# A change to a kernel

A Trainium2 kernel in Tile. Each change is traced through the code before it is run; then its result is given, and at the end why.

## The inputs

From the reference program:

~~~python
D_MODEL = 1024
BATCH = 1
SEQ = 1024
DEPTH = 1
DEC_BATCH = 1
DEC_SEQ = 64
PAST_LEN = 128
CHUNK = 64
EPS = 1e-6
ROPE_THETA = 10000.0
N_HEADS_A = 8
N_KV_A = 2
GROUP_A = N_HEADS_A // N_KV_A
HD_A = 64
D_ATT_A = N_HEADS_A * HD_A
D_KV_A = N_KV_A * HD_A
N_IDX_HEADS = 8
D_IDX = 32
D_QIDX = N_IDX_HEADS * D_IDX
IDX_SCALE = (N_IDX_HEADS * D_IDX) ** -0.5
TOPK_MAX = 256
Q_BLOCK = 128
POOL_WINDOWS = (2, 4, 8, 16)
N_POOL_GROUPS = 4
POOL_GROUP = 128
D_POOL = N_POOL_GROUPS * POOL_GROUP
POOL_HIST = 15
N_MEM = 256
N_HEADS_M = 4
HD_M = 128
D_MEM_ATT = N_HEADS_M * HD_M
N_BRANCH = 3
D_FF = -(-(8 * D_MODEL) // (3 * 256)) * 256
IN_WIDTHS = (D_ATT_A, D_KV_A, D_KV_A, D_QIDX, D_IDX, N_IDX_HEADS, D_POOL, D_MEM_ATT, N_BRANCH * D_MODEL)
D_IN = D_ATT_A + 2 * D_KV_A + D_QIDX + D_IDX + N_IDX_HEADS + D_POOL + D_MEM_ATT + N_BRANCH * D_MODEL
kernel_name = 'hybrid_dsa_pool_memory_streaming_step'
_drawn_inputs = setup_inputs
def setup_inputs(seed: int = 0) -> dict:
    key = jax.random.key(seed)
    ks = jax.random.split(key, 32)
    f32 = jnp.float32
    L = DEPTH
    def nrm(k, shape, scale):
        return jax.random.normal(k, shape, f32) * scale
    def gain(k, shape):
        return 1.0 + 0.1 * jax.random.normal(k, shape, f32)
    return {
        'x_prompt': nrm(ks[0], (BATCH, SEQ, D_MODEL), 1.0),
        'x_sample': nrm(ks[1], (DEC_BATCH, DEC_SEQ, D_MODEL), 1.0),
        'mem_prompt': nrm(ks[2], (BATCH, N_MEM, D_MODEL), 1.0),
        'cache_a_k': nrm(ks[3], (L, DEC_BATCH, PAST_LEN, N_KV_A, HD_A), 1.0),
        'cache_a_v': nrm(ks[4], (L, DEC_BATCH, PAST_LEN, N_KV_A, HD_A), 1.0),
        'cache_idx_k': nrm(ks[5], (L, DEC_BATCH, PAST_LEN, D_IDX), 1.0),
        'cache_pool': nrm(ks[6], (L, DEC_BATCH, POOL_HIST, D_POOL), 1.0),
        'cache_mem_k': nrm(ks[7], (L, DEC_BATCH, N_MEM, N_HEADS_M, HD_M), 1.0),
        'cache_mem_v': nrm(ks[8], (L, DEC_BATCH, N_MEM, N_HEADS_M, HD_M), 1.0),
        'g_mix': gain(ks[9], (L, D_MODEL)),
        'w_in': nrm(ks[10], (L, D_MODEL, D_IN), D_MODEL ** -0.5),
        'g_qa': gain(ks[11], (L, HD_A)),
        'g_ka': gain(ks[12], (L, HD_A)),
        'g_kidx': gain(ks[13], (L, D_IDX)),
        'g_qm': gain(ks[14], (L, HD_M)),
        'g_mem': gain(ks[15], (L, D_MODEL)),
        'w_mem_kv': nrm(ks[16], (L, D_MODEL, 2 * D_MEM_ATT), D_MODEL ** -0.5),
        'g_km': gain(ks[17], (L, HD_M)),
        'w_pool': nrm(ks[18], (L, N_POOL_GROUPS, POOL_GROUP, POOL_GROUP), POOL_GROUP ** -0.5),
        's_pool': gain(ks[19], (L, D_POOL)),
        'w_oa': nrm(ks[20], (L, D_ATT_A, D_MODEL), D_ATT_A ** -0.5),
        'w_ob': nrm(ks[21], (L, D_POOL, D_MODEL), D_POOL ** -0.5),
        'w_om': nrm(ks[22], (L, D_MEM_ATT, D_MODEL), D_MEM_ATT ** -0.5),
        'w_out': nrm(ks[23], (L, D_MODEL, D_MODEL), D_MODEL ** -0.5),
        'g_ffn': gain(ks[24], (L, D_MODEL)),
        'w_gate': nrm(ks[25], (L, D_MODEL, D_FF), D_MODEL ** -0.5),
        'w_up': nrm(ks[26], (L, D_MODEL, D_FF), D_MODEL ** -0.5),
        'w_down': nrm(ks[27], (L, D_FF, D_MODEL), D_FF ** -0.5),
    }
def setup_inputs(seed=0):
    import zlib
    import numpy as np
    out = dict(_drawn_inputs(seed))
    spreads = {}
    factors = {'g_qa': 4.926, 'g_qm': 8.0}
    for name, (base, spread) in spreads.items():
        noise = np.random.default_rng([zlib.crc32(name.encode()), seed]).standard_normal(out[name].shape)
        drawn = base * np.exp(spread * noise) if base else spread * noise
        out[name] = jnp.asarray(drawn.astype(out[name].dtype))
    for name, factor in factors.items():
        out[name] = (out[name] * factor).astype(out[name].dtype)
    return out
~~~

## The kernel

This version passes the check below. Parts that the changes do not touch are left out, as marked.

~~~python
from contextlib import ExitStack
import concourse.bass as bass
import concourse.tile as tile
from concourse import mybir
from concourse._compat import with_exitstack
from concourse.masks import make_identity
F32 = mybir.dt.float32
F32R = mybir.dt.float32r
AF = mybir.ActivationFunctionType
OP = mybir.AluOpType
AX = mybir.AxisListType
PSUM = bass.MemoryType.PSUM
DRAM = bass.MemoryType.DRAM
D = 1024
KT = D // 128
SEQ = 1024
DEC = 64
PAST = 128
T = SEQ + DEC
NB = 9
TS = [(b * 128, min(128, T - b * 128)) for b in range(NB)]
# ... lines 22 to 26 left out
HA, HDA = 8, 64
# ... lines 28 to 40 left out
def encoder_step(ctx: ExitStack, tc: tile.TileContext, a: dict, o: list):
    nc = tc.nc
    V, A, G, PE, SP = nc.vector, nc.scalar, nc.gpsimd, nc.tensor, nc.sync
# ... lines 44 to 46 left out
    dram = ctx.enter_context(tc.tile_pool(name="dram", bufs=1, space=DRAM))
# ... lines 48 to 60 left out
        SP.dma_start(dst, bass.AP(tensor=src.tensor, offset=src.offset + off, ap=[[0, 128], [1, n]]))
# ... lines 62 to 80 left out
    def split_tiles():
        return [wl.tile([128, 1024], F32R, name=nm, tag=nm, bufs=2) for nm in ("whi", "wlo")]
    def wblock(src, shape, raw=None, hl_=None):
        n = 1
        for s in shape:
            n *= s
        letters = "abc"[:len(shape)]
        pat = f"p ({' '.join(letters)}) -> p {' '.join(letters)}"
        kw = {l: s for l, s in zip(letters, shape)}
        raw = (raw_tile() if raw is None else raw)[:, :n]
        hi, lo = [t[:, :n] for t in (hl_ or split_tiles())]
        SP.dma_start(raw.rearrange(pat, **kw), src)
        round_hi(hi, raw)
        lo_of(lo, raw, hi)
        return hi.rearrange(pat, **kw), lo.rearrange(pat, **kw)
    last_mm = [None]
    def matmul3(ps, pairs):
        n = len(pairs) * 3
        i = 0
        for lh, ll, rh, rl in pairs:
            for l, r in ((lh, rh), (lh, rl), (ll, rh)):
                last_mm[0] = PE.matmul(ps, l, r, start=i == 0, stop=i == n - 1).ins
                i += 1
# ... lines 104 to 106 left out
    def transpose_split(src, n, hi, lo):
        for g in range(0, KT, 4):
# ... lines 109 to 120 left out
        V.scalar_tensor_tensor(h[:n], xt[:n], r[:n], g[:n], op0=OP.mult, op1=OP.mult)
        return h
    def rope(pool, out, src, n, heads, hd, C, S):
        half = hd // 2
        sz = heads * hd
        t1 = pool.tile([128, 288], F32, name="rope1", tag="rope1", bufs=1)[:n, :sz].rearrange("p (h d) -> p h d", h=heads)
        t2 = pool.tile([128, 288], F32, name="rope2", tag="rope2", bufs=1)[:n, :sz].rearrange("p (h d) -> p h d", h=heads)
        V.tensor_tensor(t1, src, C[:n, None, :].to_broadcast([n, heads, hd]), op=OP.mult)
        V.tensor_tensor(t2[:, :, :half], src[:, :, half:], S[:n, None, :half].to_broadcast([n, heads, half]), op=OP.mult)
        V.tensor_tensor(t2[:, :, half:], src[:, :, :half], S[:n, None, half:].to_broadcast([n, heads, half]), op=OP.mult)
        V.tensor_tensor(out, t1, t2, op=OP.add)
    def token_major(w, b, n_out):
        t0, n = TS[b]
        ps = mm()[:n, :n_out]
        matmul3(ps, [(hh[:, k, t0:t0 + n], hl[:, k, t0:t0 + n], w[0][:, k], w[1][:, k]) for k in range(KT)])
        return ps
    def tm_weights(pool, src, n, bufs=1):
        hi = pool.tile([128, KT, n], F32R, name="tmhi", tag="tmhi", bufs=bufs)
        lo = pool.tile([128, KT, n], F32R, name="tmlo", tag="tmlo", bufs=bufs)
        step = 1024 // n
        for k0 in range(0, KT, step):
            k1 = min(KT, k0 + step)
            raw = wp.tile([128, 1024], F32, name="raw", tag="raw", bufs=3)[:, :(k1 - k0) * n]
            raw = raw.rearrange("p (k j) -> p k j", j=n)
            SP.dma_start(raw, src[:, k0:k1])
            round_hi(hi[:, k0:k1], raw)
            lo_of(lo[:, k0:k1], raw, hi[:, k0:k1])
        return hi, lo
    def chunks_of(n):
        return [(0, n)] if n <= 512 else [(0, n // 2), (n // 2, n // 2)]
    def bank_view(ps, n):
        c = chunks_of(n)
        return ps.rearrange("p (c x) -> p c x", x=512)[:, :len(c), :c[0][1]]
    def as_view(t, n):
        return t.rearrange("p (c x) -> p c x", x=chunks_of(n)[0][1])
    side_m = dram.tile([KT, 2, 128, T], F32, name="side_m")
    side_a = dram.tile([KT, 2, 128, T], F32, name="side_a")
    gate_b = dram.tile([KT, 128, T], F32, name="gate_b")
    q_t = dram.tile([NB, 128, HA, 128], F32, name="q_t")
    q_m = dram.tile([T, 512], F32, name="q_m")
    k_t = dram.tile([128, 2, 2, SEQ + PAST + DEC], F32, name="k_t")
# ... lines 162 to 167 stand in the diff
        return wp.tile([128, 1024], F32, name="raw", tag="raw", bufs=3)
    def head_norm(pool, ps, n, heads, hd, out):
        junk = pool.tile([128, 128], F32, name="hjunk", tag="hjunk", bufs=1)
        ss = pool.tile([128, heads], F32, name="hss", tag="hss", bufs=2)
        for h in range(heads):
            A.activation(junk[:n, :hd], ps[:, h * hd:(h + 1) * hd], AF.Square, accum_out=ss[:n, h:h + 1])
        r = pool.tile([128, heads], F32, name="hr", tag="hr", bufs=2)
        rstd(r[:n], ss[:n], 1.0 / hd)
        pv = ps.rearrange("p (h d) -> p h d", h=heads)
        V.tensor_tensor(out, pv, r[:n, :, None].to_broadcast([n, heads, hd]), op=OP.mult)
    def gate_block(w, xh_, xl_, ps):
        matmul3(ps, [(w[0][:, k], w[1][:, k], xh_[:, k], xl_[:, k]) for k in range(KT)])
    sel_c = tc.tile_pool(name="sel", bufs=1, side="right")
    sel = sel_c.__enter__()
    nkey = [128 * (b + 1) for b in range(8)] + [PAST + DEC]
    score = [sel.tile([128, nkey[b]], F32, name=f"score{b}") for b in range(NB)]
    hpool_c = tc.tile_pool(name="hpool", bufs=1, side="right")
    fil = hpool = hpool_c.__enter__()
    hh = hpool.tile([128, KT, T], F32R, name="hh")
    hl = hpool.tile([128, KT, T], F32R, name="hl")
    def fraw():
        return fil.tile([128, 1024], F32, name="fraw", tag="fraw", bufs=1)
    def fgate(f):
        return wblock(a["w_gates"][f], (KT, 128), fraw())
    def fps(cn):
        return psum[0].tile([128, 512], F32, name="fl", tag="fl", bufs=n_fl[0])[:, :cn]
    def fsig(w, c0, cn):
        ps = fps(cn)
        gate_block(w, hh[:, :, c0:c0 + cn], hl[:, :, c0:c0 + cn], ps)
        sg = fil.tile([128, 384], F32, name="fsg", tag="fsg", bufs=FSG)[:, :cn]
        A.activation(sg, ps, AF.Tanh, scale=0.5)
        return sg
    first = []
    ip_c = tc.tile_pool(name="idx", bufs=1)
    ip = ip_c.__enter__()
    with tc.tile_pool(name="xphase", bufs=1) as xp:
        gmix = xp.tile([128, D], F32, name="gmix")
        for b in range(NB):
            t0, n = TS[b]
            xt = xp.tile([128, D], F32, name="xt", tag="xt", bufs=2) if b % 2 else raw_tile()
            SP.dma_start(xt[:n], xrows(b))
# ... lines 209 to 216 left out
            transpose_split(xt, n, hh[:, :, t0:t0 + n], hl[:, :, t0:t0 + n])
# ... lines 218 to 223 left out
    if True:
# ... lines 225 to 231 left out
        kstack = ip.tile([128, SEQ + PAST + DEC], F32R, name="kstack")
# ... lines 233 to 242 left out
        stack_key(ck, 128, SEQ)
# ... lines 244 to 260 left out
        def idx_trans(b, qr, wv):
            t0, n = TS[b]
            stack_key(qr[:n, 8], n, t0 if b < 8 else SEQ + PAST)
# ... lines 264 to 277 left out
        def idx_scores(b, qt, wv):
            n = TS[b][1]
            nk = nkey[b]
            k0 = 0 if b < 8 else SEQ
# ... lines 282 to 301 left out
    with tc.tile_pool(name="mem", bufs=1) as mp:
# ... lines 303 to 306 left out
        mh = mp.tile([128, KT, 256], F32R, name="mh")
        ml = mp.tile([128, KT, 256], F32R, name="ml")
        for i in range(2):
            xt = raw_tile()
# ... lines 311 to 313 left out
        for c in range(4):
            w = tm_weights(mp, a["w_mem_kv"][c], 256)
            for i in range(2):
                ts = slice(i * 128, (i + 1) * 128)
                ps = mm()[:, :256]
                matmul3(ps, [(mh[:, k, ts], ml[:, k, ts], w[0][:, k], w[1][:, k]) for k in range(KT)])
# ... lines 320 to 322 left out
                if c < 2:
                    head_norm(mp, ps, 128, 2, 128, kv)
                    V.tensor_tensor(kv, kv, gkm[:, None, :].to_broadcast([128, 2, 128]), op=OP.mult)
                    SP.dma_start(o[6][ts, cs], kf)
                    SP.dma_start(mem_k[ts, cs], kf)
                else:
                    A.copy(kf, ps)
                    SP.dma_start(o[7][ts, cs], kf)
                    SP.dma_start(mem_v[ts, cs], kf)
    bp_c = tc.tile_pool(name="bmix", bufs=1)
    bp = bp_c.__enter__()
    bh = bp.tile([128, 4, T], F32R, name="bh")
    bl = bp.tile([128, 4, T], F32R, name="bl")
    if True:
        W0 = 15 + SEQ + 15
# ... lines 338 to 342 left out
        with tc.tile_pool(name="pool", bufs=1) as pp:
            fix = pp.tile([128, 4, 16], F32, name="fix")
            SP.dma_start(fix, bass.AP(tensor=a["fix"].tensor, offset=a["fix"].offset, ap=[[0, 128], [16, 4], [1, 16]]))
            hist = raw_tile()
# ... lines 347 to 352 left out
            pwr = raw_tile()[:, :512]
# ... lines 354 to 356 left out
            def pooled(g, ph, pl):
                for c0, cn in CH:
                    c1 = c0 + cn
                    ps = mm()[:, :cn]
                    matmul3(ps, [(pwh[:, g], pwl[:, g], ph[:, c0:c1], pl[:, c0:c1])])
                    A.activation(bh[:, g, c0:c1], ps, AF.Copy, scale=spool_c[:, g:g + 1])
                    V.scalar_tensor_tensor(bl[:, g, c0:c1], ps, spool_c[:, g:g + 1], bh[:, g, c0:c1].bitcast(F32),
                                           op0=OP.mult, op1=OP.subtract)
            wait = []
            for g, win in enumerate(WINDOWS):
                wts = [pp.tile([128, 1024], F32R, name=nm, tag=nm, bufs=1) for nm in ("uhi", "ulo")]
                wh, wlo = wblock(a["w_ub"][g], (KT, 128), None, wts)
                e = pp.tile([128, E_], F32, name="e", tag="e", bufs=1)
                V.memset(e[:, 0:15], 0.0)
                G.tensor_scalar(e[:, 15 + SEQ:W0], hc[:, g], 1.0, 1.0, op0=OP.mult, op1=OP.mult)
                for c0, cn in CH:
                    ps = mm()
                    gate_block((wh, wlo), hh[:, :, c0:c0 + cn], hl[:, :, c0:c0 + cn], ps[:, :cn])
                    m = min(cn, SEQ - c0)
# ... lines 376 to 381 left out
                PE.transpose(ps[:15, 0:128], e[:, SEQ:SEQ + 15], ident)
# ... lines 383 to 395 left out
                ph = phl.tile([128, T], F32R, name="ph", tag="ph", bufs=1)
                pl = phl.tile([128, T], F32R, name="pl", tag="pl", bufs=1)
                for d0, d1, s0 in ((0, SEQ, 15), (SEQ, T, W0)):
# ... lines 399 to 402 left out
    with tc.tile_pool(name="qm", bufs=1) as tp:
# ... lines 404 to 414 left out
    with tc.tile_pool(name="qa", bufs=1) as qp:
# ... lines 416 to 469 left out
        vc = raw_tile()[:, :128]
        SP.dma_start(vc, a["cache_a_v"])
        keep_v(vc.rearrange("p (k d) -> p k d", k=2), 128, SEQ)
        kc = raw_tile()[:, :128]
        SP.dma_start(kc, a["cache_a_k"])
        last = (key_split(kc.rearrange("p (k d) -> p k d", k=2), 128), 128, keys_to(SEQ, 128))
        tables("g_ka")
        w = tm_weights(qp, a["w_kv"], 256)
        for b in range(NB):
            t0, n = TS[b]
            ps = token_major(w, b, 256)
            kn = qp.tile([128, 4, HDA], F32, name="qn", tag="qn", bufs=2)[:, :2]
            head_norm(qp, ps[:, :128], n, 2, HDA, kn[:n])
            kr = qp.tile([128, 4, HDA], F32, name="qr", tag="qr", bufs=2)
            rope(qp, kr[:n, :2], kn[:n], n, 2, HDA, cosa[:, b], sina[:, b])
            A.copy(kr[:n, 2:].rearrange("p h d -> p (h d)"), ps[:, 128:])
            kf = kr[:n, :2].rearrange("p h d -> p (h d)")
            vf = kr[:n, 2:].rearrange("p h d -> p (h d)")
            SP.dma_start(o[2][t0:t0 + n] if b < 8 else o[8], kf)
            SP.dma_start(o[3][t0:t0 + n] if b < 8 else o[9], vf)
            kd = key_split(kr[:n, :2], n)
            four_t(*last)
            c0 = t0 if b < 8 else SEQ + PAST
            keep_v(kr[:n, 2:], n, c0)
            last = (kd, n, keys_to(c0, n))
        four_t(*last)
    def fill_gate(base, dst, f0=0, f1=KT):
        for f in range(f0, f1):
            w = fgate(base + f)
            for c0, cn in CH:
                A.dma_start(dst[f, :, c0:c0 + cn], fsig(w, c0, cn))
    def fill_ob():
        for f in range(KT):
            if f % 2 == 0:
                ow = wblock(a["w_ob"][f:f + 2].rearrange("f p k j -> p f k j"), (2, 4, 128), fraw())
            for c0, cn in CH:
                c1 = c0 + cn
                pt = fil.tile([128, 384], F32, name="fpt", tag="fpt", bufs=3)[:, :cn]
                SP.dma_start(pt, gate_b[f, :, c0:c1])
                ps = fps(cn)
                matmul3(ps, [(ow[0][:, f % 2, k], ow[1][:, f % 2, k], bh[:, k, c0:c1], bl[:, k, c0:c1]) for k in range(4)])
                V.scalar_tensor_tensor(pt, pt, 1.0, ps, op0=OP.add, op1=OP.mult)
                SP.dma_start(side_m[f, 1, :, c0:c1], pt)
    om_w = {}
    def merge_bufs(src, f, c0, c1):
        t = gp.tile([128, 2, 384], F32, name="gt", tag="gt", bufs=4)[:, :, :c1 - c0]
# ... lines 516 to 529 stand in the diff
    for c0, cn in CH:
        for f, w in enumerate(first):
            A.dma_start(gate_b[f, :, c0:c0 + cn], fsig(w, c0, cn))
    fill_gate(8, gate_b, 2, 8)
    fill_gate(16, side_m[:, 0], 0, 8)
    fill_ob()
    MS = 128 ** -0.5
    if True:
        moh, mol = bh, bl
        gp_c = tc.tile_pool(name="gp", bufs=1)
        gp = gp_c.__enter__()
        with tc.tile_pool(name="matw", bufs=1) as mp:
            def mem_softmax(ps, n):
                pv = ps[:n].rearrange("p (h m) -> p h m", h=2)
                mx = mp.tile([128, 2], F32, name="mx", tag="mx", bufs=3)[:n]
                V.tensor_reduce(mx, pv, axis=AX.X, op=OP.max)
                V.tensor_scalar(mx, mx, -MS, None, op0=OP.mult)
                ex = mp.tile([128, 2, 256], F32, name="ex", tag="ex", bufs=2)[:n]
                sm = mp.tile([128, 2], F32, name="sm", tag="sm", bufs=3)[:n]
                for h in range(2):
                    A.activation(ex[:, h], pv[:, h], AF.Exp, bias=mx[:, h:h + 1], scale=MS, accum_out=sm[:, h:h + 1])
                V.reciprocal(sm, sm)
                for h in range(2):
                    G.tensor_scalar(ex[:, h], ex[:, h], sm[:, h:h + 1], 0.5, op0=OP.mult, op1=OP.mult)
                return ex
            def probs_t(ex, n):
                pt = mm()
                for j in range(4):
                    PE.transpose(pt[:, j * 128:j * 128 + n], ex[:, j // 2, (j % 2) * 128:(j % 2) * 128 + 128], ident[:n, :n])
                return pt.rearrange("p (j t) -> p j t", j=4)[:, :, :n]
            def mem_tiles(ksrc, vsrc, half):
                cs = slice(half * 256, half * 256 + 256)
                kc = raw_tile()[:, :512].rearrange("p (i c) -> p i c", i=2)
                SP.dma_start(kc, ksrc[:, cs].rearrange("(i p) c -> p i c", p=128))
                vc = raw_tile()[:, :512].rearrange("p (i c) -> p i c", i=2)
                SP.dma_start(vc, vsrc[:, cs].rearrange("(i p) c -> p i c", p=128))
                pt = mm()
                for h in range(2):
                    for i in range(2):
                        PE.transpose(pt[:, h * 256 + i * 128:h * 256 + i * 128 + 128], kc[:, i, h * 128:(h + 1) * 128], ident)
                return pt, vc
            def queries(t0, n, half):
                qn = mp.tile([128, 256], F32, name="qn", tag="qn", bufs=2)[:n]
                SP.dma_start(qn, q_m[t0:t0 + n, half * 256:half * 256 + 256])
                ps = mm()
# ... lines 575 to 580 stand in the diff
            def gates_between(lag=2):
                while gates and (not lag or (KT * 3 - len(gates)) * 11 // 12 <= len(steps) - 1):
                    f, (c0, cn) = gates.pop(0)
                    if c0 == 0:
                        gate_w[:] = fgate(f)
                    with tc.issue_after(steps[max(0, len(steps) - 1 - lag)]):
                        A.dma_start(side_a[f, 0, :, c0:c0 + cn], fsig(gate_w, c0, cn))
            for half in range(2):
                hs2 = slice(2 * half, 2 * half + 2)
                pt, vc = mem_tiles(mem_k, mem_v, half)
                kh = mp.tile([128, 512], F32R, name="kh", tag="kh", bufs=1)
                kl = mp.tile([128, 512], F32R, name="kl", tag="kl", bufs=1)
                A.copy(kh, pt)
                lo_of(kl, pt, kh)
                vh = mp.tile([128, 2, 256], F32R, name="vh", tag="vh", bufs=1)
                vl = mp.tile([128, 2, 256], F32R, name="vl", tag="vl", bufs=1)
                A.copy(vh, vc)
                lo_of(vl, vc, vh)
                def query_of(t):
                    ps = queries(t * 128, 128, half)
                    qh = mp.tile([128, 256], F32R, name="qh", tag="qh", bufs=2)
                    ql = mp.tile([128, 256], F32R, name="ql", tag="ql", bufs=2)
                    A.activation(qh, ps, AF.Copy, scale=gqm_c)
                    V.scalar_tensor_tensor(ql, ps, gqm_c, qh.bitcast(F32), op0=OP.mult, op1=OP.subtract)
                    return qh, ql
                def probs_of(qh, ql):
                    lg = mm()
                    for h in range(2):
                        hs = slice(h * 128, (h + 1) * 128)
                        ms = slice(h * 256, (h + 1) * 256)
                        matmul3(lg[:, ms], [(qh[:, hs], ql[:, hs], kh[:, ms], kl[:, ms])])
                    return mem_softmax(lg, 128)
                def values_of(t, ex, pp_):
                    i = t % 2
                    if i == 0:
                        pp_[:] = [mp.tile([128, 4, 256], F32R, name="ph", tag="ph", bufs=1),
                                  mp.tile([128, 4, 256], F32R, name="pl", tag="pl", bufs=1)]
                    ph, pl = pp_
                    js = slice(i * 128, (i + 1) * 128)
                    pt = probs_t(ex, 128)
                    A.copy(ph[:, :, js], pt)
                    lo_of(pl[:, :, js], pt, ph[:, :, js])
                    if i == 0:
                        return
                    ps = mm()
                    for h in range(2):
                        hs = slice(h * 128, (h + 1) * 128)
                        matmul3(ps[:, h * 256:(h + 1) * 256],
                                [(vh[:, i, hs], vl[:, i, hs], ph[:, h * 2 + i], pl[:, h * 2 + i]) for i in range(2)])
                    pv = ps.rearrange("p (h t) -> p h t", h=2)
# ... lines 631 to 636 stand in the diff
                        kct = raw_tile()[:, :512]
                        A.copy(kct, pt)
                        sm_[:] = [vc, kct]
                    if t == 2:
                        ps = queries(SEQ, 64, half)
                        qs = mp.tile([128, 128], F32, name="qss", tag="qss", bufs=1)
                        A.activation(qs, ps, AF.Copy, scale=gqm_c)
                        sm_.append(qs)
                    if t == 4:
                        lg = mm()
                        for h in range(2):
                            PE.matmul(lg[:64, h * 256:(h + 1) * 256], sm_[2][:, h * 64:(h + 1) * 64],
                                      sm_[1][:, h * 256:(h + 1) * 256], start=True, stop=True)
                        sm_.append(mem_softmax(lg, 64))
                    if t == 6:
                        pt = probs_t(sm_[3], 64)
                        pT = mp.tile([128, 256], F32, name="pTs", tag="qn", bufs=2).rearrange("p (j t) -> p j t", j=4)
                        A.copy(pT, pt)
                        sm_.append(pT)
                    if t == 7:
                        ps = mm()[:, :128]
                        for h in range(2):
                            for i in range(2):
                                PE.matmul(ps[:, h * 64:(h + 1) * 64], sm_[0][:, i, h * 128:(h + 1) * 128],
                                          sm_[4][:, h * 2 + i], start=i == 0, stop=i == 1)
# ... lines 662 to 667 stand in the diff
                        qs_[t] = query_of(t)
                    if 0 <= t - 1 < 8:
                        exs[t - 1] = probs_of(*qs_[t - 1])
                    if 0 <= t - 3 < 8:
                        values_of(t - 3, exs[t - 3], pp_)
# ... lines 673 to 679 stand in the diff
    kv_c = tc.tile_pool(name="kvp", bufs=1)
    kT = kv_c.__enter__().tile([128, 2, 2, SEQ + PAST + DEC], F32R, name="kT")
    def load_keys(c0, c1):
        SP.dma_start(kT[:, :, :, c0:c1].bitcast(F32), k_t[:, :, :, c0:c1])
    load_keys(0, 384)
    for b in range(2):
        V.memset(score[b], 0.0)
        V.memset(score[b][0:64, nkey[b] - 64:], -NEG)
    def select(tag, tiles, on_act):
        ns = len(tiles)
        def small(name, dt=F32):
            return hpool.tile([128, ns], dt, name=f"{name}_{tag}")
        junk = hpool.tile([128, max(nkey[b] for b in tiles)], F16, name=f"junk_{tag}")
        ssum, cut0, cuta, cutb, sgn = small("ssum"), small("cut0"), small("cuta"), small("cutb"), small("sgn")
        tbit, cand, hit = small("tbit", I32), small("cand", I32), small("hit", I32)
        V.memset(ssum, 0.0)
        V.memset(tbit, -2 ** 31 if on_act else 0)
        cols = [(j, b, TS[b][1], nkey[b], 256 if b < 8 else 48) for j, b in enumerate(tiles)]
        for j, b, n, nk, k in cols:
            js = slice(j, j + 1)
            if on_act:
                va, vb_ = float(2 * k - nk - 1), 0.0
            else:
                va, vb_ = k - (nk + 1) / 2.0, (nk + 1) / 2.0
            V.memset(cuta[:, js], va)
            V.memset(cutb[:, js], vb_)
            V.memset(cut0[:, js], va + vb_)
            if b < 8:
                V.memset(score[b][0:64, nk - 64:], INADM)
        def count(bias, scale=None):
            for j, b, n, nk, k in cols:
                sc = score[b][:n]
                bj = 0.0 if bias is None else bias[:n, j:j + 1]
                sj = ssum[:n, j:j + 1]
                if on_act:
                    A.activation(junk[:n, :nk], sc, AF.Sign, bias=bj,
                                 scale=1.0 if scale is None else scale[:n, j:j + 1], accum_out=sj)
                else:
                    V.tensor_scalar(junk[:n, :nk], sc, bj, None, op0=OP.is_ge, op1=OP.add, accum_out=sj)
        def signed(b, n, j):
            V.tensor_scalar(score[b][:n], score[b][:n], sgn[:n, j:j + 1], None, op0=OP.mult)
# ... lines 721 to 744 left out
                V.tensor_scalar(snk[:, j:j + 1], cuta[:, j:j + 1], 0.5, (1 + nk) / 2.0, op0=OP.mult, op1=OP.add)
                signed(b, n, j)
                V.tensor_scalar(junk[:n, :nk], score[b][:n], cand[:n, j:j + 1].bitcast(F32), None,
                                op0=OP.is_ge, op1=OP.add, accum_out=ssum[:n, j:j + 1])
            V.tensor_tensor(hit, ssum, snk, op=OP.is_ge)
            V.copy_predicated(tbit, hit, cand)
        thr, rank, step, got = small("thr"), small("rank"), small("step"), small("got")
        V.tensor_tensor(thr, tbit.bitcast(F32), sgn, op=OP.mult)
        V.memset(rank, 0.0)
        for j, b, n, nk, k in cols:
            signed(b, n, j)
            V.memset(cut0[:, j:j + 1], float(2 * k - nk) if on_act else float(k))
            s = score[b][:n]
            above = junk[:n, :nk]
            V.tensor_scalar(above, s, thr[:n, j:j + 1], 4096.0, op0=OP.is_gt, op1=OP.mult)
            V.scalar_tensor_tensor(s, s, thr[:n, j:j + 1], ramp[:n, :nk], op0=OP.is_equal, op1=OP.mult)
            V.tensor_tensor(s, s, above, op=OP.add)
        for bit in range(10, -1, -1):
            if on_act:
                V.tensor_scalar(step, rank, -1.0, 0.5 - 2.0 ** bit, op0=OP.mult, op1=OP.add)
            else:
                V.tensor_scalar(step, rank, 2.0 ** bit, None, op0=OP.add)
            count(step)
            V.tensor_tensor(got, ssum, cut0, op=OP.is_ge)
            V.scalar_tensor_tensor(rank, got, 2.0 ** bit, rank, op0=OP.mult, op1=OP.add)
        for j, b, n, nk, k in cols:
            V.tensor_scalar(score[b][:n], score[b][:n], rank[:n, j:j + 1], -NEG, op0=OP.is_lt, op1=OP.mult)
    ramp = hpool.tile([128, 1024], F16, name="ramp")
    G.iota(ramp, pattern=[[-1, 1024]], base=1024, channel_multiplier=0, allow_small_or_imprecise_dtypes=True)
    select("a", ACT_SEL, True)
    select("v", DVE_SEL, False)
    hpool_c.__exit__(None, None, None)
    ps1_c.__exit__(None, None, None)
    ps2_c = tc.tile_pool(name="ps2", bufs=1, space=PSUM)
    psum[0] = ps2_c.__enter__()
    n_mm[0], n_fl[0] = 2, 1
    kv2_c = tc.tile_pool(name="kvp2", bufs=1, side="right")
    kvp = kv2_c.__enter__()
    vb = kvp.tile([128, 10, 2, 2, HDA], F32R, name="vb")
    aoh, aol = bh, bl
    ORDER = (0, 2, 1, 3)
    BLOCKS = (2, 0, 1, 3, 8, 4, 5, 6, 7)
# ... lines 787 to 799 stand in the diff
                    load_values(0, 4)
                if b == 3:
                    load_values(4, 9)
                    SP.dma_start(vb[:64, 9].rearrange("p k s d -> p (k s d)").bitcast(F32),
# ... lines 804 to 809 stand in the diff
            if True:
                probs = []
                sm = ap_.tile([128, 4], F32, name="sm", tag="sm", bufs=4)[:n]
                for g in ORDER:
                    h = kv * 4 + g
                    if nk > 512:
                        lg = tr()
                    elif g in (0, 1):
                        lp = tr()
                        lg = lp[:, :512]
                    else:
                        lg = lp[:, 512:]
                    for i, (c, cn) in enumerate(chunks_of(nk)):
                        for s in range(2):
                            PE.matmul(lg[:n, i * 512:i * 512 + cn], qT[:, h, :n], kT[:, kv, s, k0 + c:k0 + c + cn],
                                      start=s == 0, stop=s == 1)
                    pr = wide("pr")[:n, :nk]
                    mx = ap_.tile([128, 1], F32, name="mx", tag="mx", bufs=4)[:n]
                    V.tensor_tensor_reduce(as_view(pr, nk), bank_view(lg, nk)[:n], as_view(score[b][:n], nk),
                                           scale=1.0, scalar=3.4e38, op0=OP.add, op1=OP.min, accum_out=mx)
                    A.activation(pr, pr, AF.Exp, bias=mx, scale=-1.0, accum_out=sm[:, len(probs):len(probs) + 1])
                    probs.append(pr)
                G.tensor_tensor(sm, sm, mone[:n].to_broadcast([n, 4]), op=OP.pow)
                for j, pr in enumerate(probs):
                    G.tensor_scalar(pr, pr, sm[:, j:j + 1], 0.5, op0=OP.mult, op1=OP.mult)
                return probs
        def values(b, kv, probs):
            t0, n = TS[b]
            nk = nkey[b]
            blocks = [(j * 128, 128, j) for j in range(nk // 128)] if b < 8 else [(0, 128, 8), (128, 64, 9)]
            if True:
                acc = psum[0].tile([128, 512], F32, name="acc", tag="acc", bufs=1)[:, :4 * n]
                nj = len(blocks)
                for ji, (c, cn, vi) in enumerate(blocks):
                    pt = mm() if rest or ji % 3 != 2 else fps(512)
                    for i in range(4):
                        PE.transpose(pt[:cn, i * n:(i + 1) * n], probs[i][:, c:c + cn], ident[:n, :n])
                    ph = ap_.tile([128, 512], F32R, name="ph", tag="ph", bufs=3)[:cn, :4 * n]
                    pl = ap_.tile([128, 512], F32R, name="pl", tag="pl", bufs=3)[:cn, :4 * n]
                    A.copy(ph, pt[:cn, :4 * n])
                    lo_of(pl, pt[:cn, :4 * n], ph)
                    vv = vb[:cn, vi, kv].rearrange("p s d -> p (s d)")
                    for i, r in enumerate((ph, pl)):
                        PE.matmul(acc, vv, r, start=ji == 0 and i == 0, stop=ji == nj - 1 and i == 1)
                ot = ap_.tile([128, 2, 256], F32, name="ot", tag="ot", bufs=1)[:, :, :2 * n]
                A.copy(ot[0:64, 0], acc[64:128, :2 * n])
                A.copy(ot[64:128, 0], acc[0:64, 2 * n:])
                V.tensor_tensor(ot[0:64, 1], acc[0:64, :2 * n], ot[0:64, 0], op=OP.add)
                V.tensor_tensor(ot[64:128, 1], acc[64:128, 2 * n:], ot[64:128, 0], op=OP.add)
                av = ot[:, 1].rearrange("p (c t) -> p c t", c=2)
                cs = slice(kv * 2, kv * 2 + 2)
                A.copy(aoh[:, cs, t0:t0 + n], av)
                lo_of(aol[:, cs, t0:t0 + n], av, aoh[:, cs, t0:t0 + n])
        todo = None
        for i in range(3):
            fill_om(*rest.pop(0), other=i % 3 > 0)
        def fill(upto, n=0):
            while rest and (n > 0 or rest[0][1] <= upto):
                fill_om(*rest.pop(0))
                n -= 1
        for b in BLOCKS:
            qT = queries_t(b)
            for kv in range(2):
                probs = softmax(b, kv, qT)
                if todo:
                    fill(todo[0] // 3 if todo[0] < 8 else 2)
                    values(*todo)
                todo = (b, kv, probs)
                fill(-1, 1)
        values(*todo)
    kv2_c.__exit__(None, None, None)
    kv_c.__exit__(None, None, None)
    sel_c.__exit__(None, None, None)
    ps2_c.__exit__(None, None, None)
    third[0] = 1
    yp_c = tc.tile_pool(name="yp", bufs=1, side="right")
    yp = yp_c.__enter__()
    ys = [None, yp.tile([128, KT, SETS[1][1]], F32, name="y1")]
    y_d = dram.tile([KT, 128, T], F32, name="y_d")
    mix_c, mixed = [], []
    for i in (1, 0):
        if i == 0:
            y0_c = tc.tile_pool(name="y0p", bufs=1, side="right")
            y0p = y0_c.__enter__()
            ys[0] = y0p.tile([128, KT, SETS[0][1]], F32, name="y0")
        mix_c.append(tc.tile_pool(name=f"mix{i}", bufs=1, side="right"))
        mix = mix_c[-1].__enter__()
        mixed.insert(0, [mix.tile([128, KT, SETS[i][1]], F32R, name=f"x{nm}{i}") for nm in "hl"])
    ps3_c = tc.tile_pool(name="ps3", bufs=1, space=PSUM)
    psum[0] = ctx.enter_context(ps3_c)
    n_mm[0] = 8
    for k in range(KT):
        for i, (t0, n) in enumerate(SETS):
            SP.dma_start(ys[i][:, k], a["x_t"][k][:, t0:t0 + n])
    gp_c.__exit__(None, None, None)
    row_c = tc.tile_pool(name="row", bufs=1)
    row = row_c.__enter__()
    for f in range(KT):
        sides = row.tile([128, 2, T], F32, name="side", tag="side", bufs=3)
        SP.dma_start(sides, side_a[f].rearrange("s p t -> p s t"))
        if f % 2 == 0:
            ow = wblock(a["w_oa"][f:f + 2].rearrange("f p k j -> p f k j"), (2, 4, 128))
        for c0, cn in ACH:
            c1 = c0 + cn
            gt, pin = sides[:, 0, c0:c1], sides[:, 1, c0:c1]
            ps = mm()[:, :cn]
            matmul3(ps, [(ow[0][:, f % 2, k], ow[1][:, f % 2, k], aoh[:, k, c0:c1], aol[:, k, c0:c1]) for k in range(4)])
            V.scalar_tensor_tensor(gt, gt, 1.0, ps, op0=OP.add, op1=OP.mult)
            V.tensor_tensor(pin, pin, gt, op=OP.add)
            i = int(c0 >= SETS[1][0])
            d = slice(c0 - SETS[i][0], c1 - SETS[i][0])
# ... lines 921 to 929 left out
    def out_proj(i, between={}):
# ... lines 931 to 933 left out
        for f in range(KT):
            if f in between:
                between[f]()
            wo = wblock(a["w_out"][f], (KT, 128))
            for c0, cn in ([(t0, n)] if n <= 512 else halves(i)):
                c1, d0, d1 = c0 + cn, c0 - t0, c0 - t0 + cn
# ... lines 940 to 942 left out
                SP.dma_start(y_d[f, :, c0:c1], y[:, f, d0:d1])
# ... lines 944 to 950 left out
    def norm_stat(i, sq):
# ... lines 952 to 954 left out
        for j, s in enumerate(starts):
# ... lines 956 to 960 left out
        for j, dg in enumerate(dgs):
            V.tensor_scalar(dg, ident, r[:, j:j + 1], None, op0=OP.mult)
        return dgs, starts
    def norm_rows(i, dgs, starts):
        n = SETS[i][1]
        rb = yp.tile([128, 576], F32, name="rb", tag="rb", bufs=1)
        for c0 in range(0, n, 512):
# ... lines 968 to 973 left out
            c1 = min(c0 + 512, n)
            A.copy(rb[:, c0:c1], ps[:, :c1 - c0])
        return rb
    def combos(pool, i):
        h = SETS[i][1] // 2
        return [[pool.tile([128, 4, h], F32R, name=f"{nm}{q}") for q in range(7)] for nm in ("hi", "lo")]
# ... lines 980 to 998 left out
    def pair_product(name, p, sets, outs, finish, loaded=None):
        raws = []
        for e in range(2):
            raw = raw_tile() if name == "w_up" else fa.tile([128, 1024], F32, name="fr", tag="fr", bufs=2)
            ld = SP.dma_start(raw.rearrange("p (k j) -> p k j", k=KT), a[name][p + e * NP])
# ... lines 1004 to 1049 left out
    def keep_u(i, p, u, t):
        c0, c1 = UC[i], UC[i + 1]
# ... lines 1052 to 1054 left out
        def store():
            SP.dma_start(u_d[p][0, :, c0:c1], b11)
            SP.dma_start(u_d[p][1:3, :, c0:c1].rearrange("q p t -> p q t"), u[:, 1])
            SP.dma_start(u_d[p][3:7, :, c0:c1].rearrange("q p t -> p q t"), t)
        return store
    def down_load(p):
        pool, tag, n = ((dn, "ud", T), (b12_p, "b12", 1024))[p % 2 == 0]
        rs = [pool.tile([128, n], F32, name="dr", tag=tag, bufs=2)[:, :1024] for e in range(2)]
        for e, r in enumerate(rs):
            SP.dma_start(r.rearrange("p (f j) -> p f j", f=KT), a["w_down"][2 * p + e])
# ... lines 1065 to 1071 left out
    def down_store(p, rs):
        for e, r in enumerate(rs):
            SP.dma_start(s_d[p][e], r)
    def direct(p, between={}):
# ... lines 1076 to 1079 left out
        for name in ("w_gate", "w_up"):
            for e in range(2):
                if (name, e) in between:
                    between[name, e]()
                w = wblock(a[name][p + e * NP], (KT, 128))
                for c in range(2):
                    ps = mm()[:, :h]
                    matmul3(ps, [(w[0][:, k], w[1][:, k], blocks[c][k // 4][0][:, k % 4], blocks[c][k // 4][1][:, k % 4])
                                 for k in range(KT)])
# ... lines 1089 to 1094 left out
        keep_u(0, p, gv, raw_tile().rearrange("p (q t) -> p q t", q=4))()
    def hidden(p, sets):
        def out(i, nm, bufs):
            h = SETS[i][1] // 2
            return fu.tile([128, 2, 2, h], F32, name=f"{nm}{i}", tag=f"{nm}{i}", bufs=bufs)
# ... lines 1100 to 1141 left out
    UC = (0, SETS[0][1] // 2, T // 2)
    u_d = [dram.tile([7, 128, T // 2], F32, name=f"u{p}") for p in range(NP)]
    s_d = [dram.tile([2, 128, 1024], F32, name=f"s{p}") for p in range(NP)]
# ... lines 1145 to 1152 left out
    b12_hl = [b12_p.tile([128, 4, 256], F32R, name=f"b12{nm}", tag="b12", bufs=2) for nm in "hl"]
# ... lines 1154 to 1187 left out
    def down_block(q, p):
        early = late is None
        if early:
            raw, uf = raw_tile()[:, :512], fa.tile([128, 1024], F32, name="fr", tag="fr", bufs=2)[:, :T // 2]
            wh, wlo = [t[:, :512] for t in split_tiles()]
            ud = dn.tile([128, T], F32R, name="ud", tag="ud", bufs=2)
            uh, ul = ud[:, :T // 2], ud[:, T // 2:]
        else:
            raw = late.tile([128, 512], F32, name="raw2", tag="raw2", bufs=8)
            uf = late.tile([128, T // 2], F32, name="uf", tag="uf", bufs=8)
            wh, wlo = [late.tile([128, 512], F32R, name=nm, tag=nm, bufs=8) for nm in ("wh2", "wl2")]
            uh, ul = [late.tile([128, T // 2], F32R, name=nm, tag=nm, bufs=8) for nm in ("uh2", "ul2")]
# ... lines 1200 to 1211 left out
    def down_mm(acc, ops, f, i, start, stop):
        wh, wlo, uh, ul = ops
        fs, cs = slice(f * 128, f * 128 + 128), slice(UC[i], UC[i + 1])
        for j, (l, r) in enumerate(((wh, uh), (wh, ul), (wlo, uh))):
# ... lines 1216 to 1219 left out
    for q, first_, last_, fh, c, done in ((4, True, False, 1, 1, False), (2, False, True, 0, 1, False), (1, True, True, 0, 0, False),
# ... lines 1221 to 1232 left out
        for p in range(NP):
# ... lines 1234 to 1239 left out
            if q == 4 and p == 2:
                yl = late.tile([128, KT, T], F32, name="yl")
# ... lines 1242 to 1255 left out
        for f, i in FI:
            for j, ops in enumerate(held):
# ... lines 1258 to 1261 left out
_OUTS = [(1, 1024, 1024), (1, 64, 1024), (1, 1, 1024, 2, 64), (1, 1, 1024, 2, 64), (1, 1, 1024, 32), (1, 1, 15, 512),
         (1, 1, 256, 4, 128), (1, 1, 256, 4, 128), (1, 1, 64, 2, 64), (1, 1, 64, 2, 64), (1, 1, 64, 32), (1, 1, 15, 512)]
_FLAT = [(KT, 128, T), None, (1024, 128), (1024, 128), (1024, 32), (15, 512),
         (256, 512), (256, 512), (64, 128), (64, 128), (64, 32), (15, 512)]
def _rope_tables(np, half):
    inv = np.float32(10000.0) ** (-np.arange(half, dtype=np.float32) / np.float32(half))
    pos = np.concatenate([np.arange(SEQ), PAST + np.arange(DEC), np.zeros(NB * 128 - T, np.int64)]).astype(np.float32)
# ... lines 1269 to 1271 left out
def kernel(**inputs):
# ... lines 1273 to 1281 left out
    for g, win in enumerate(WINDOWS):
# ... lines 1283 to 1286 left out
    arr = {
# ... lines 1288 to 1291 left out
        "x_t": np.concatenate([x["x_prompt"][0], x["x_sample"][0]]).T.reshape(KT, 128, T),
# ... lines 1293 to 1296 left out
        "w_oa": cols(x["w_oa"][0], 128), "w_ob": cols(x["w_ob"][0], 128), "w_om": cols(x["w_om"][0], 128),
        "w_out": cols(x["w_out"][0], 128), "w_gate": cols(x["w_gate"][0], 128), "w_up": cols(x["w_up"][0], 128),
        "w_down": x["w_down"][0].reshape(2, NP, 128, KT, 128).transpose(1, 0, 2, 3, 4).reshape(NF, 128, KT, 128),
# ... lines 1300 to 1309 left out
    outs = [nc.dram_tensor(f"out_{i}_dram", s, F32, kind="ExternalOutput").ap() if s else None for i, s in enumerate(_FLAT)]
# ... lines 1311 to 1313 left out
    y_all = np.asarray(r.results[0]["out_0_dram"]).reshape(D, T).T
    rest = tuple(np.asarray(r.results[0][f"out_{i}_dram"]).reshape(s) for i, s in enumerate(_OUTS) if i > 1)
    return (y_all[:SEQ].reshape(_OUTS[0]), y_all[SEQ:].reshape(_OUTS[1])) + rest
~~~

## The check

Each version is built for the chip and then run in the instruction-level simulator with its race detector on. The run must end, and the outputs must be finite and agree with the reference within bounds. A version can fail by a data race, a semaphore race, a deadlock, NaN or inf, wrong values, a read of memory that it has not written, or a refusal by the build. The simulator fills memory that was never written with NaN and refuses most reads of bytes that still belong to an earlier tile. Tile gives a tile its slot at its first write; tiles of one tag take their slots in the order in which the code first writes them, while other ready work may be reordered; a deadlock over slots is found when the kernel is built. The race detector takes semaphore waits and drains, with what follows from them, as order. Queue order serves between TensorE's matmuls and transposes, except in the row-tile case below; on another engine it does not order a compute instruction's write after an earlier compute instruction's read, whatever the distance. It also counts as data races, when nothing orders them, two engines on one PSUM bank and 32-partition quadrant, reads included; two matmuls from different row tiles of one tiling mode into one bank and quadrant; and two Pool instructions in which different Q7 cores both read or both write the same 16 partitions, the cores being counted from each operand's start partition. A wait on an engine's compute instruction covers its earlier compute instructions. Most reads of SBUF or PSUM bytes last written under another tensor's name are refused, padding included.

## Change 1, to the kernel above

~~~diff
--- before.py
+++ after.py
@@ -162,6 +162,7 @@
     v_t = dram.tile([SEQ + PAST + DEC, 2, 2, HDA], F32, name="v_t")
     mem_k = dram.tile([256, 512], F32, name="mem_k")
     mem_v = dram.tile([256, 512], F32, name="mem_v")
+    mo_d = dram.tile([2, 128, 4, T - 384], F32, name="mo_d")
     def xrows(b):
         return a["x_prompt"][b * 128:(b + 1) * 128] if b < 8 else a["x_sample"]
     def raw_tile():
@@ -516,14 +517,15 @@
         SP.dma_start(t, src[f, :, :, c0:c1].rearrange("s p t -> p s t"))
         return t[:, 0], t[:, 1]
     def fill_om(f, ci, other=False):
-        if f % 2 == 0:
-            om_w[ci] = wblock(a["w_om"][f:f + 2].rearrange("f p k j -> p f k j"), (2, 4, 128))
-        ow = om_w[ci]
+        if f % 2 == 0 and ci < 2:
+            om_w[0] = wblock(a["w_om"][f:f + 2].rearrange("f p k j -> p f k j"), (2, 4, 128))
+        ow = om_w[0]
         c0, cn = OCH[ci]
         c1 = c0 + cn
+        oh, ol = [t[:, :, c0 - 384:c1 - 384] for t in mo2] if ci else (bh[:, :, c0:c1], bl[:, :, c0:c1])
         gt, pin = merge_bufs(side_m, f, c0, c1)
         ps = mm()[:, :cn] if other else fps(cn)
-        matmul3(ps, [(ow[0][:, f % 2, k], ow[1][:, f % 2, k], bh[:, k, c0:c1], bl[:, k, c0:c1]) for k in range(4)])
+        matmul3(ps, [(ow[0][:, f % 2, k], ow[1][:, f % 2, k], oh[:, k], ol[:, k]) for k in range(4)])
         V.scalar_tensor_tensor(gt, gt, 1.0, ps, op0=OP.add, op1=OP.mult)
         G.tensor_tensor(pin, pin, gt, op=OP.add)
         SP.dma_start(side_a[f, 1, :, c0:c1], pin)
@@ -575,6 +577,9 @@
                 for h in range(2):
                     PE.transpose(ps[:, h * n:(h + 1) * n], qn[:, h * 128:(h + 1) * 128], ident[:n, :n])
                 return ps[:, :2 * n]
+            def keep_mo(hs2, c0, c1):
+                for i, t in enumerate((moh, mol)):
+                    SP.dma_start(mo_d[i, :, hs2, c0 - 384:c1 - 384], t[:, hs2, c0:c1].bitcast(F32))
             steps = []
             gates = [(f, c) for f in range(KT) for c in CH]
             gate_w = []
@@ -631,6 +636,8 @@
                     ts = slice((t - 1) * 128, (t + 1) * 128)
                     A.copy(moh[:, hs2, ts], pv)
                     lo_of(mol[:, hs2, ts], pv, moh[:, hs2, ts])
+                    if t > 2:
+                        keep_mo(hs2, max(384, ts.start), ts.stop)
                 def sample(t):
                     if t == 1:
                         pt, vc = mem_tiles(a["cache_mem_k"], a["cache_mem_v"], half)
@@ -662,6 +669,7 @@
                         pv = ps.rearrange("p (h t) -> p h t", h=2)
                         A.copy(moh[:, hs2, SEQ:], pv)
                         lo_of(mol[:, hs2, SEQ:], pv, moh[:, hs2, SEQ:])
+                        keep_mo(hs2, SEQ, T)
                 qs_, exs, pp_, sm_ = {}, {}, [], []
                 for t in range(11):
                     if t < 8:
@@ -673,7 +681,8 @@
                     sample(t)
                     steps.append(last_mm[0])
                     gates_between()
-    rest = [(f, ci) for ci in range(3) for f in range(KT)]
+    rest = [(f, 0) for f in range(KT)] + [(f, ci) for f in range(KT) for ci in (1, 2)]
+    mo2 = []
     gates_between(0)
     for _ in range(1):
         fill_om(*rest.pop(0))
@@ -787,13 +796,16 @@
     KEYS_AT = {0: (384, 768), 3: (768, SEQ + PAST + DEC)}
     with tc.tile_pool(name="att", bufs=1, side="right") as ap_:
         def wide(name):
-            return ap_.tile([128, 1024], F32, name=name, tag="pr", bufs=12)
+            wides[0] += 1
+            return raw_tile() if wides[0] % 5 == 0 else ap_.tile([128, 1024], F32, name=name, tag="pr", bufs=8)
+        wides = [0]
+        mo2[:] = [ap_.tile([128, 4, T - 384], F32R, name=f"mo2{nm}") for nm in "hl"]
         def load_values(b0, b1):
             SP.dma_start(vb[:, b0:b1].rearrange("p b k s d -> p b (k s d)").bitcast(F32),
                          v_t[b0 * 128:b1 * 128].rearrange("(b p) k s d -> p b (k s d)", p=128))
         def queries_t(b):
             n = TS[b][1]
-            qT = ap_.tile([128, HA, 128], F32R, name="qT", tag="qT", bufs=3)
+            qT = ap_.tile([128, HA, 128], F32R, name="qT", tag="qT", bufs=2)
             ld = SP.dma_start(qT[:, :, :n].bitcast(F32), q_t[b, :, :, :n])
             with tc.issue_after(ld.ins):
                 if b == BLOCKS[0]:
@@ -804,6 +816,9 @@
                                  v_t[SEQ + PAST:].rearrange("p k s d -> p (k s d)"))
                 if b in KEYS_AT:
                     load_keys(*KEYS_AT[b])
+                if b == BLOCKS[1]:
+                    for i in range(2):
+                        SP.dma_start(mo2[i].bitcast(F32), mo_d[i])
             return qT
         def softmax(b, kv, qT):
             n, nk, k0 = TS[b][1], nkey[b], 0 if b < 8 else SEQ
~~~

### Trace

**Step 1. The hunks in order.**
- Hunk 1 adds a DRAM tile `mo_d`, shape [2, 128, 4, 704].
- Hunk 2 makes `fill_om` keep one weight block `om_w[0]`, loaded when `f % 2 == 0 and ci < 2`. For ci 1 and 2 the moving operand becomes `mo2`, shifted by 384.
- Hunk 3 adds `keep_mo`, two SP DMAs from `moh`/`mol` into `mo_d`.
- Hunks 4 and 5 call it from `values_of` when `t > 2`, and from `sample` at t == 7.
- Hunk 6 reorders `rest` to eight (f, 0) entries followed by (f, 1), (f, 2) pairs, and creates an empty list `mo2`.
- Hunk 7 sends every fifth `wide` to the tag "raw" (bufs 3), cuts "pr" from 12 to 8 and "qT" from 3 to 2, and names two F32R tiles `mo2h` and `mo2l`.
- Hunk 8 loads them from `mo_d` inside `queries_t` when `b == BLOCKS[1]`.

**Step 2. Does `mo_d` get every byte that is later loaded?** `values_of` returns early when i == 0, so it reaches the new lines at t = 1, 3, 5, 7.
- At t = 1, ts is 0..256 and `t > 2` is false.
- At t = 3, ts is 256..512 and `max(384, ts.start)` gives columns 384..512, which is `mo_d` 0..128.
- At t = 5 it is 512..768, giving 128..384. At t = 7 it is 768..1024, giving 384..640.
- `keep_mo(hs2, SEQ, T)` writes 640..704.

The two halves cover hs2 0..2 and 2..4, and the loop over `(moh, mol)` covers both i. The two writes into `moh` and `mol` precede each DMA in code, so Tile tracks them. All 704 columns have a writer, under the name `mo_d`.

**Step 3. Is the bitcast DMA legal?** `t[:, hs2, c0:c1].bitcast(F32)` has an F32 source and `mo_d` is F32, so there is no cast. The Trainium skill's DMA page ties casts to the GpSimd queue, and a float32r destination counts as one. Here both sides are F32 after the bitcast, in `mo2[i].bitcast(F32)` too. SP may issue it. The partition is dim 0 on the SBUF side.

**Step 4. Does the single `om_w[0]` always hold the right block?** In the first part, (0,0) loads f 0 and 1, (1,0) uses the second half, (2,0) loads f 2 and 3, and so on to (7,0). In the second part, (0,1) loads f 0 and 1 again; (0,2), (1,1) and (1,2) reuse it; (2,1) loads f 2 and 3. The last trip, (7,2), uses the block loaded at (6,1). The index `f % 2` matches each time, and `ci < 2` keeps (0,2) from reloading. The block is right on every trip.

**Step 5. Can the probabilities run out of slots?** Each `softmax` makes four `wide` calls, and `values(*todo)` comes after the next `softmax`, so eight are live. Any eight consecutive calls hold one or two multiples of five, so at most seven are in "pr", which has 8. At most two are in "raw". At call 20 (fifth softmax), call 15 is still live while call 10 was released by `values` after the fourth, so one raw slot remains for `wblock`. That slot's release needs only `round_hi` and `lo_of`, not `values`. No cycle shows here.

**Step 6. Space.** "pr" loses 4 × 4096 = 16384 bytes per partition and "qT" loses 8 × 128 × 4 = 4096, together 20480. `mo2` adds 2 × 4 × 704 × 4 = 22528. Growth is 2048 bytes. Other pool sizes are left out, so the total cannot be formed.

**Step 7. Is `mo2` written before `fill_om` reads it?** The write is `SP.dma_start(mo2[i].bitcast(F32), mo_d[i])`, reached in `queries_t(b)` only for b == BLOCKS[1], and `BLOCKS = (2, 0, 1, 3, 8, 4, 5, 6, 7)`, so at b = 0, the second outer trip. The pops must be counted. `rest` starts with eight ci = 0 entries, since KT = 1024 // 128 = 8.
- `for _ in range(1): fill_om(*rest.pop(0))` takes (0,0).
- `for i in range(3): fill_om(*rest.pop(0), other=i % 3 > 0)` takes (1,0), (2,0), (3,0).
- b = 2, kv = 0: `todo` is None, so only `fill(-1, 1)` runs, taking (4,0).
- b = 2, kv = 1: after `softmax`, `fill(todo[0] // 3 ...)` is `fill(0)`. It takes (5,0), (6,0), (7,0) and stops because `rest[0][1]` is 1.
- `values(2, 0, ...)` runs, `todo` becomes (2, 1, probs), and `fill(-1, 1)` runs with n = 1. The condition `n > 0` ignores `upto`, so it takes (0,1).

That call has ci = 1. `oh, ol = [t[:, :, c0 - 384:c1 - 384] for t in mo2]` slices `mo2h` and `mo2l`, and `matmul3` reads them. Only afterwards does the outer loop reach b = 0 and issue the DMA.

**Step 8. Can anything rescue that read?** The list is already filled with the tile objects by `mo2[:] = [...]`, so Python does not fail on an empty list. No other printed line writes `mo2`. The load stands later in the code, so dependency tracking makes it follow the read as a write after a read rather than precede it. Reordering of ready work therefore cannot move it ahead. Extra pops in unseen lines would only bring (0,1) forward. The count 1 + 3 + 1 + 3 = 8 exhausts ci = 0 exactly, so the ninth pop is the faulty one. The matmul reads tiles with no first write.

**Step 9. Would overwritten `bh` columns also matter?** For block 3, `fill(1)` stops at an (f, 2) entry, leaving (f, 1) entries undone while `values` overwrites `aoh` at columns 384 and up. Those entries now read `mo2`, not `bh`, so nothing is lost. The ci = 0 entries are all popped before the first `values`, whose block is 2. That part holds.

**Step 10. Weighing.** Steps 2 to 5 and 9 close, and the space total of step 6 stays unformed. Step 7 is certain on every schedule: the matmuls of `fill_om(0, 1)` at the end of block 2 read `mo2h` and `mo2l` before any write. NaN in the result would be only a consequence. The builder might object to a tile with no slot, but the nature of the fault is a read of unwritten memory. The forecast is a failure by such a read.

Verdict before the run: it reads memory that it has not written, or goes out of bounds (chance of passing: 4 in 100).

### Result

The version read memory that it had not written, or went out of bounds.

~~~text
RuntimeError: Attempt to read data for sbuf tensor mo2h_8581 (id: 1029) accessed memory that's potentially conflicting with
  - hh_105 (line 187, id: 19)
~~~

## Trying a fix

Steps 7 and 8 found it: `fill_om(0, 1)`, the ninth pop, reads `mo2` during block 2, before `BLOCKS[1]` loads it. `mo2h_8581` names that unwritten operand; `hh_105`, line 187, owned its bytes. The load must precede this pop, so it moves to `BLOCKS[0]`.

~~~diff
--- before.py
+++ after.py
@@ -817,5 +817,5 @@
                 if b in KEYS_AT:
                     load_keys(*KEYS_AT[b])
-                if b == BLOCKS[1]:
+                if b == BLOCKS[0]:
                     for i in range(2):
                         SP.dma_start(mo2[i].bitcast(F32), mo_d[i])
~~~

`queries_t(2)` now writes both `mo2` tiles before either softmax and before the ninth pop; every `mo_d` write stands earlier. Their slots were already named in `att`, so no space is added. The earlier load must wait for users of the old bytes, but these do not depend on later code. The remaining risk is the shared raw tag: two probability tiles can be live, leaving one slot for `wblock`, which should suffice. Chance of passing: 84 in 100.

The patched version passed the check.

The run confirms that loading `mo2` at `BLOCKS[0]` cures the fault and that the raw slots suffice; the patched version was not run on a chip. The patch keeps the whole change and gives up only the deferral of the load past block 2. Holding back block 2's last `fill(-1, 1)` until the load has been issued is another place to mend, which was not run. That the old bytes' users depend on no later code rests partly on lines left out.

## Why change 1 failed

The deciding rule comes from the check: most reads of bytes last written under another tensor's name are refused, so the load of a tile's bytes must stand in the code before the first matmul that reads them. Before the change `fill_om` read `bh` and `bl` for every ci, which were already written.

A chip would be harmed, by the code: stale bytes would be multiplied and stored to `side_a[0, 1]`, with the load ordered only after that read (not run).

The trace in hindsight. Step 7 decided it, and its count holds. Recounted and sound: the 704 columns of step 2, call 15 and call 20 in step 5, the 2048 bytes of step 6, and step 9's stop at an (f, 2) entry.

The first result settles two doubts. The build gave `mo2h` an address despite the early read, which step 10 had left open, and space sufficed, which step 6 could not total. The pass of the patched version bears out step 5's finding of no cycle over slots. Step 9 leans on a line left out: `OCH`, whose bounds are not printed. Step 8 does not, since `mo2` is new with this change and the diff prints every line that names it.

To carry over. When a change moves an operand into a tile filled by a load placed inside a loop, count the queue's pops up to that trip and check that the first consumer of the new tile comes after the load in code order.
